# Attention phases reordered to k, q, v, with the layer-0 modulation tail and the next phase's second weight split moved around the norm boundary

A Trainium2 kernel in raw Bass, reviewed for correctness before it was run.

## The reference

~~~python
import math
import jax, jax.numpy as jnp
from jax import lax
import numpy as np
D_MODEL = 1024
BATCH = 1
SEQ = 256
DEPTH = 4
GRID_W = 64
CTX_LEN = 256
N_MIXERS = 3
N_HEADS = 16
HEAD_DIM = D_MODEL // N_HEADS
WIN_H = 8
WIN_W = 16
CONV_W = 3
POOL_WINDOWS = (2, 4, 8, 16)
N_POOL_GROUPS = len(POOL_WINDOWS)
POOL_GC = D_MODEL // N_POOL_GROUPS
D_FF = ((8 * D_MODEL // 3 + 255) // 256) * 256
N_MOD = 6
EPS = 1e-6
N_LAYERS_A = (DEPTH + 2) // 3
N_LAYERS_B = (DEPTH + 1) // 3
N_LAYERS_C = DEPTH // 3
kernel_name = "hybrid_natten_shortconv_pool_dit"
def rms_norm(x, g):
    xf = x.astype(jnp.float32)
    y = xf * lax.rsqrt(jnp.mean(xf * xf, axis=-1, keepdims=True) + EPS)
    return (y * g.astype(jnp.float32)).astype(x.dtype)
def modulate(h, shift, scale):
    return h * (1 + scale) + shift
def swiglu(h, w1, w3, w2):
    return (jax.nn.silu(h @ w1) * (h @ w3)) @ w2
def neighbourhood_attention(hx, hc, w_qkv, w_o, rpb, need_ctx_out):
    B, N, D = hx.shape
    L = hc.shape[1]
    rows = N // GRID_W
    kh = min(WIN_H, rows)
    scale = HEAD_DIM ** -0.5
    qkv = (hx @ w_qkv).reshape(B, rows, GRID_W, 3, N_HEADS, HEAD_DIM)
    q = qkv[:, :, :, 0] * scale
    k = qkv[:, :, :, 1]
    v = qkv[:, :, :, 2]
    qkv_c = (hc @ w_qkv).reshape(B, L, 3, N_HEADS, HEAD_DIM)
    q_c = qkv_c[:, :, 0] * scale
    k_c = qkv_c[:, :, 1]
    v_c = qkv_c[:, :, 2]
    qc = np.arange(GRID_W)[:, None]
    kc = np.arange(GRID_W)[None, :]
    col_start = np.clip(qc - WIN_W // 2, 0, GRID_W - WIN_W)
    col_mask = (kc >= col_start) & (kc < col_start + WIN_W)
    dc_idx = np.clip(kc - qc, -(WIN_W - 1), WIN_W - 1) + (WIN_W - 1)
    rpb_cols = rpb.astype(jnp.float32)[:, :, dc_idx]
    def row_block(r):
        start = jnp.clip(r - kh // 2, 0, rows - kh)
        k_band = lax.dynamic_slice_in_dim(k, start, kh, axis=1)
        v_band = lax.dynamic_slice_in_dim(v, start, kh, axis=1)
        q_r = lax.dynamic_index_in_dim(q, r, axis=1, keepdims=False)
        dr_idx = start + jnp.arange(kh) - r + (WIN_H - 1)
        bias = jnp.take(rpb_cols, dr_idx, axis=1).transpose(0, 2, 1, 3)
        s_lat = jnp.einsum('bqhd,brkhd->bhqrk', q_r, k_band).astype(jnp.float32) + bias[None]
        s_lat = jnp.where(col_mask[None, None, :, None, :], s_lat, -jnp.inf)
        s_lat = s_lat.reshape(B, N_HEADS, GRID_W, kh * GRID_W)
        s_ctx = jnp.einsum('bqhd,blhd->bhql', q_r, k_c).astype(jnp.float32)
        p = jax.nn.softmax(jnp.concatenate([s_lat, s_ctx], axis=-1), axis=-1).astype(v.dtype)
        o = jnp.einsum('bhqk,bkhd->bqhd', p[..., :kh * GRID_W],
                       v_band.reshape(B, kh * GRID_W, N_HEADS, HEAD_DIM))
        o = o + jnp.einsum('bhql,blhd->bqhd', p[..., kh * GRID_W:], v_c)
        return o
    o = lax.map(row_block, jnp.arange(rows))
    yx = o.transpose(1, 0, 2, 3, 4).reshape(B, N, D) @ w_o
    yc = None
    if need_ctx_out:
        s = jnp.einsum('blhd,bmhd->bhlm', q_c, k_c).astype(jnp.float32)
        p = jax.nn.softmax(s, axis=-1).astype(v_c.dtype)
        yc = jnp.einsum('bhlm,bmhd->blhd', p, v_c).reshape(B, L, D) @ w_o
    return yx, yc
def dwconv3_centred(u, w):
    up = jnp.pad(u, ((0, 0), (1, 1), (0, 0)))
    return up[:, :-2] * w[0] + up[:, 1:-1] * w[1] + up[:, 2:] * w[2]
def short_conv_mixer(h, w_in, conv_w, w_out):
    gb, gc, val = jnp.split(h @ w_in, 3, axis=-1)
    return (gb * dwconv3_centred(gc * val, conv_w)) @ w_out
def multiscale_pool_mixer(h, w_grp, ch_scale):
    B, N, D = h.shape
    hf = h.astype(jnp.float32)
    cs = jnp.concatenate([jnp.zeros((B, 1, D), jnp.float32), jnp.cumsum(hf, axis=1)], axis=1)
    t = np.arange(N)
    outs = []
    for g, win in enumerate(POOL_WINDOWS):
        lo = np.maximum(t - win // 2, 0)
        hi = np.minimum(t + win // 2, N)
        cnt = (hi - lo).astype(np.float32)
        sl = slice(g * POOL_GC, (g + 1) * POOL_GC)
        mean = (cs[:, hi, sl] - cs[:, lo, sl]) / cnt[None, :, None]
        outs.append(mean - hf[..., sl])
    pooled = jnp.stack(outs, axis=2).astype(h.dtype)
    y = jnp.einsum('bngc,gcd->bngd', pooled, w_grp).reshape(B, N, D)
    return y * ch_scale
def setup_inputs(seed: int = 0) -> dict:
    key = jax.random.key(seed)
    ks = jax.random.split(key, 20)
    D, F = D_MODEL, D_FF
    f32 = jnp.float32
    def nrm(k, shape, s):
        return jax.random.normal(k, shape, f32) * s
    return {
        "x": nrm(ks[0], (BATCH, SEQ, D), 1.0),
        "c": nrm(ks[1], (BATCH, D), 1.0),
        "ctx": nrm(ks[2], (BATCH, CTX_LEN, D), 1.0),
        "c_ctx": nrm(ks[3], (D,), 1.0),
        "adaln_w": nrm(ks[4], (DEPTH, D, N_MOD * D), 0.5 * D ** -0.5),
        "adaln_b": nrm(ks[5], (DEPTH, N_MOD * D), 0.02),
        "norm_mix_g": 1.0 + nrm(ks[6], (DEPTH, D), 0.05),
        "norm_ffn_g": 1.0 + nrm(ks[7], (DEPTH, D), 0.05),
        "ffn_w1": nrm(ks[8], (DEPTH, D, F), D ** -0.5),
        "ffn_w3": nrm(ks[9], (DEPTH, D, F), D ** -0.5),
        "ffn_w2": nrm(ks[10], (DEPTH, F, D), F ** -0.5),
        "na_w_qkv": nrm(ks[11], (N_LAYERS_A, D, 3 * D), D ** -0.5),
        "na_w_o": nrm(ks[12], (N_LAYERS_A, D, D), D ** -0.5),
        "na_rpb": nrm(ks[13], (N_LAYERS_A, N_HEADS, 2 * WIN_H - 1, 2 * WIN_W - 1), 0.2),
        "sc_w_in": nrm(ks[14], (N_LAYERS_B, D, 3 * D), D ** -0.5),
        "sc_conv_w": nrm(ks[15], (N_LAYERS_B, CONV_W, D), CONV_W ** -0.5),
        "sc_w_out": nrm(ks[16], (N_LAYERS_B, D, D), D ** -0.5),
        "pool_w": nrm(ks[17], (N_LAYERS_C, N_POOL_GROUPS, POOL_GC, POOL_GC), POOL_GC ** -0.5),
        "pool_scale": 1.0 + nrm(ks[18], (N_LAYERS_C, D), 0.1),
        "final_g": 1.0 + nrm(ks[19], (D,), 0.05),
    }
def reference(x, c, ctx, c_ctx, adaln_w, adaln_b, norm_mix_g, norm_ffn_g, ffn_w1, ffn_w3, ffn_w2,
              na_w_qkv, na_w_o, na_rpb, sc_w_in, sc_conv_w, sc_w_out, pool_w, pool_scale, final_g):
    silu_c = jax.nn.silu(c)
    silu_cc = jax.nn.silu(c_ctx)
    for layer in range(DEPTH):
        kind = layer % N_MIXERS
        j = layer // N_MIXERS
        need_ctx_out = layer < DEPTH - 1
        mx = jnp.split((silu_c @ adaln_w[layer] + adaln_b[layer])[:, None, :], N_MOD, axis=-1)
        mc = jnp.split(silu_cc @ adaln_w[layer] + adaln_b[layer], N_MOD, axis=-1)
        hx = modulate(rms_norm(x, norm_mix_g[layer]), mx[0], mx[1])
        if kind == 0 or need_ctx_out:
            hc = modulate(rms_norm(ctx, norm_mix_g[layer]), mc[0], mc[1])
        if kind == 0:
            yx, yc = neighbourhood_attention(hx, hc, na_w_qkv[j], na_w_o[j], na_rpb[j], need_ctx_out)
        elif kind == 1:
            yx = short_conv_mixer(hx, sc_w_in[j], sc_conv_w[j], sc_w_out[j])
            yc = short_conv_mixer(hc, sc_w_in[j], sc_conv_w[j], sc_w_out[j]) if need_ctx_out else None
        else:
            yx = multiscale_pool_mixer(hx, pool_w[j], pool_scale[j])
            yc = multiscale_pool_mixer(hc, pool_w[j], pool_scale[j]) if need_ctx_out else None
        x = x + mx[2] * yx
        hx = modulate(rms_norm(x, norm_ffn_g[layer]), mx[3], mx[4])
        x = x + mx[5] * swiglu(hx, ffn_w1[layer], ffn_w3[layer], ffn_w2[layer])
        if need_ctx_out:
            ctx = ctx + mc[2] * yc
            hc = modulate(rms_norm(ctx, norm_ffn_g[layer]), mc[3], mc[4])
            ctx = ctx + mc[5] * swiglu(hc, ffn_w1[layer], ffn_w3[layer], ffn_w2[layer])
    return rms_norm(x, final_g)
_drawn_inputs = setup_inputs
def setup_inputs(seed=0):
    import zlib
    import numpy as np
    out = dict(_drawn_inputs(seed))
    spreads = {}
    factors = {'na_rpb': 8.0}
    for name, (base, spread) in spreads.items():
        noise = np.random.default_rng([zlib.crc32(name.encode()), seed]).standard_normal(out[name].shape)
        drawn = base * np.exp(spread * noise) if base else spread * noise
        out[name] = __import__('jax').numpy.asarray(drawn.astype(out[name].dtype))
    for name, factor in factors.items():
        out[name] = (out[name] * factor).astype(out[name].dtype)
    return out
~~~

## The kernel before

This version passed the check below.

Parts that the change does not touch are left out, as marked.

~~~python
from contextlib import ExitStack
from typing import NamedTuple
import numpy as np
import concourse.bass as bass
from concourse import mybir
F32 = mybir.dt.float32
F32R = mybir.dt.float32r
ALU = mybir.AluOpType
ACT = mybir.ActivationFunctionType
AXX = mybir.AxisListType.X
P = 128
EPS = 1e-6
GRID_W = 64
WIN_W = 16
CONV_W = 3
POOL_WINDOWS = (2, 4, 8, 16)
N_MOD = 6
BIG = 3.0e38
UC = 256
AC = 512
PAD = 8
class Phase(NamedTuple):
    name: str
    layer: int
    units: int
    slabs: int
    tokens: int
    unit0: int
    fresh: bool = False
    ada_iters: int = 0
    ada_layer: int = 0
    ada_group: int = 0
    ada_unit0: int = 0
    chunk0: int = 0
    tile0: int = 0
def sections(ph):
    total = ph.units // 2
    cuts = sorted({0, min(ph.ada_iters, total), total - 1, total})
    for a, b in zip(cuts, cuts[1:]):
        yield a, b - a, a < ph.ada_iters, a == total - 1
def iterate(eng, first, count, body):
    if count == 1:
# ... lines 43 to 46 left out
def plan(kt, ff_tiles, depth, n_tok, n_lat):
    phases = []
    counts = {"unit": 0, "ada": 0, "chunk": 0}
    groups = N_MOD * kt * P // AC
    def add(name, layer, units, slabs, tokens, ada_iters=0, ada_layer=0, ada_group=0, chunks=0, **kw):
        phases.append(Phase(name, layer, units, slabs, tokens, counts["unit"], ada_iters=ada_iters,
                            ada_layer=ada_layer, ada_group=ada_group, ada_unit0=counts["ada"],
                            chunk0=counts["chunk"], **kw))
        counts["unit"] += units
        counts["ada"] += 2 * ada_iters
        counts["chunk"] += chunks
    wide = kt * P // UC
    half = (ff_tiles // 2 + 1) // 2 * 2
    for layer in range(depth):
        kind = layer % 3
        last = layer == depth - 1
        tok = n_lat if last else n_tok
        own = 2 if layer == 0 else 0
        if kind == 0:
            add("q", layer, wide, kt, tok, fresh=True, ada_iters=own, ada_group=4)
            add("k", layer, wide, kt, n_tok, ada_iters=own, ada_group=6)
            add("v", layer, wide, kt, n_tok, ada_iters=own, ada_group=8)
            add("wo", layer, wide, kt, tok, ada_iters=own, ada_group=10)
        elif kind == 1:
            add("conv", layer, 2 * wide, kt, tok, fresh=True)
            add("gateb", layer, wide, kt, tok, chunks=wide)
            add("scout", layer, wide, kt, tok)
        else:
            add("pool", layer, len(POOL_WINDOWS), kt // len(POOL_WINDOWS), tok, chunks=wide)
        nxt = 0 if last else 1
        tiles = (half, ff_tiles - half)
        per = [nxt * tiles[0] // 2, nxt * 2]
        per.append(nxt * (groups - sum(per)))
        add("up", layer, tiles[0], kt, tok, per[0], layer + 1, 0, tiles[0] // 2, fresh=True)
        add("down", layer, 2 * wide, tiles[0] // 2, tok, per[1], layer + 1, per[0])
        add("up", layer, tiles[1], kt, tok, per[2], layer + 1, per[0] + per[1], tiles[1] // 2,
            tile0=tiles[0])
        add("down", layer, 2 * wide, tiles[1] // 2, tok, tile0=tiles[0])
    return phases
def build(nc, x, c, ctx, c_ctx, adaln_w, adaln_b, norm_mix_g, norm_ffn_g, ffn_w1, ffn_w3, ffn_w2,
          na_w_qkv, na_w_o, na_rpb, sc_w_in, sc_conv_w, sc_w_out, pool_w, pool_scale, final_g, out):
    _, SEQ, D = x.shape
    CTX = ctx.shape[1]
    DEPTH = adaln_w.shape[0]
    FF = ffn_w1.shape[2]
    HEADS, DR, DC = na_rpb.shape[1:]
    KT = D // P
    TOK = SEQ + CTX
    ROWS = SEQ // GRID_W
    HD = D // HEADS
    SCALE = float(HD) ** -0.5
    FT = FF // P
    NC = N_MOD * KT
    AG = AC // P
    assert (SEQ, CTX, HD, DEPTH, DR // 2 + 1) == (256, 256, 64, 4, 8) and ROWS <= 8 and FF % UC == 0
    phases = plan(KT, FT, DEPTH, TOK, SEQ)
    following = dict(zip(range(len(phases)), phases[1:]))
    HALF = phases[[p.name for p in phases].index("up")].units
    place = [(nc.sbuf_base + 63) // 64 * 64]
# ... lines 106 to 130 left out
    PW = SEQ + 2 * PAD
# ... lines 132 to 135 left out
    PG = 2 * D // AC
# ... lines 137 to 140 left out
    TR = 6
# ... lines 142 to 171 left out
    pair = [nc.alloc_psum_tensor(f"pair{p}", [P, 2, 512], F32) for p in range(2)]
    sbank = [pair[0][:, 0, :], pair[0][:, 1, :], pair[1][:, 0, :], pair[1][:, 1, :]]
    ptb = [nc.alloc_psum_tensor(f"ptb{p}", [P, 512], F32) for p in range(2)]
    adap = nc.alloc_psum_tensor("adap", [P, 512], F32)
    ssp = nc.alloc_psum_tensor("ssp", [P, 512], F32)
# ... lines 177 to 179 left out
    V_B = 0
    V_GM = DEPTH * NC
    V_GF = V_GM + DEPTH * KT
    V_CW = V_GF + DEPTH * KT
    V_PS = V_CW + CONV_W * KT
    V_FG = V_PS + KT
    V_C = V_FG + KT
    V_END = V_C + 2 * KT
# ... lines 188 to 204 left out
    def sem(name):
        return nc.alloc_semaphore(name)
# ... lines 207 to 234 left out
    ATT = [layer for layer in range(DEPTH) if layer % 3 == 0]
    JOBS = {layer: (2 * SEQ // P if layer == DEPTH - 1 else 2 * TOK // P) for layer in ATT}
    JBASE = {layer: sum(KT * JOBS[m] for m in ATT if m < layer) for layer in ATT}
# ... lines 238 to 246 left out
    def pair_base(r):
        return (KT // 2) * (r - 1)
    def streams(r):
        return norm_tokens(r) // SEQ
    def stream_base(r):
        return sum(streams(q) for q in range(r))
    def h_base(r):
        return KT * sum(streams(q) for q in range(r) if not pools(q))
    def pools(r):
# ... lines 256 to 295 left out
    with nc.Block() as block:
# ... lines 297 to 352 left out
        def _(pool):
# ... lines 354 to 389 left out
            def widest_sums():
                r = [q for q in range(2 * DEPTH) if pools(q)][0]
                pool.wait_ge(hh_done, KT * stream_base(r + 1))
                pool.wait_ge(pads_ready, 1)
                window_sums(len(POOL_WINDOWS) - 1, nc.gpsimd, link).then_inc(sums_ready, 1)
            for a, layer in enumerate(ATT):
                J, B = JOBS[layer], JBASE[layer]
                def masks(j, start):
                    for par in range(2):
                        pool.wait_ge(bias_in[par], (j + (a * KT + 1)) * 16 * ROWS)
                        if not start:
                            pool.wait_ge(nm_done, j * J + (B - J + par * (J // 2) + 2))
                        elif a:
                            pool.wait_ge(nm_done, B)
                        nc.gpsimd.tensor_tensor(
                            biasm[:, par, :, :].rearrange("p q (r c) -> p (q r) c", c=GRID_W),
                            braw[:, par, :, :].rearrange("p q (r c) -> p (q r) c", c=GRID_W),
                            wide_mask, ALU.add).then_inc(bias_ready, 1)
                masks(0, True)
                with pool.Fori(1, KT) as j:
                    masks(j, False)
# ... lines 411 to 413 left out
        def _(pe):
            mm, tp = nc.tensor.matmul, nc.tensor.transpose
            def reduce_ada(ph, i):
                a = i * 2 + (ph.ada_unit0 + 1)
                pe.wait_ge(ada_ops, a * 8 + 8)
                for s in range(2):
                    for t in range(AG):
                        col = (i + ph.ada_group) * AG + (s * NC + t)
                        ins = mm(adap[:, bass.ds(col, 1)], acc[:, s, t * P:(t + 1) * P], ones[:, 0:1],
                                 start=True, stop=True)
                ins.then_inc(ada_reduced, 1)
            def source(ph, kt, par, n):
                if ph.name == "down":
                    t = par * ph.slabs + kt
                    return uhi[:, t, n], ulo[:, t, n]
                if ph.name == "scout":
                    return yhi[:, kt, n], ylo[:, kt, n]
                return hhi[:, kt, n], hlo[:, kt, n]
            def slab_wait(ph, i, par, kt):
                if ph.name == "k" and par == 0 and kt == 0:
                    pe.wait_ge(h_done, h_base(2 * ph.layer + 1))
                elif ph.name == "scout" and par == 0 and kt % 2 == 0:
                    pe.wait_ge(u_done, ph.chunk0 - KT // 2 + kt // 2 + 1)
                elif ph.name == "down" and (par * ph.slabs + kt) % 2 == 0 or ph.name == "down" and kt == 0:
                    chunks = (HALF if ph.tile0 == 0 else FT - HALF) // 2
                    pe.wait_ge(u_done, ph.chunk0 - chunks + (par * ph.slabs + kt) // 2 + 1)
            def ready(ph, i, par):
                n = i * 2 + (ph.unit0 + par)
                if ph.name == "pool":
                    pe.wait_ge(u_done, ph.chunk0 + 2 * i + par + 1)
                pe.wait_ge(lo_done, n + 1)
                if not (isinstance(i, int) and n < 2):
                    pe.wait_ge(drained[par], i + ph.unit0 // 2)
            def slab(ph, i, par, kt, n):
                for m in range(2):
                    ins = products(ph, i, par, kt, n, m, pair[par][:, m, n])
                return ins
# ... lines 451 to 457 left out
            def first_units(ph):
                r = 2 * ph.layer + (1 if ph.name == "up" else 0)
                for s in range(ph.tokens // SEQ):
                    for par in range(2):
                        if s == 0:
                            ready(ph, 0, par)
                        for kt in range(ph.slabs):
                            if par == 0:
                                pe.wait_ge(h_done, h_base(r) + s * KT + kt + 1)
                            ins = slab(ph, 0, par, kt, cols(s))
                        if s == ph.tokens // SEQ - 1:
                            ins.then_inc(pe_done, 1)
            def last_unit(ph, i):
# ... lines 471 to 478 left out
                sum_squares(norm_of(ph), 1)
            def unit(ph, i, par, start, reduced=None):
                ready(ph, i, par)
                out = pair[par]
                if ph.name == "v":
                    for tt in range(ph.tokens // P):
                        t = slice(tt * P, (tt + 1) * P)
                        o = out[:, tt // 2, tt % 2 * UC:(tt % 2 + 1) * UC]
                        for kt in range(ph.slabs):
                            mm(o, hhi[:, kt, t], whi[:, par, kt, :], start=kt == 0, stop=False)
                            mm(o, hlo[:, kt, t], whi[:, par, kt, :], start=False, stop=False)
                            ins = mm(o, hhi[:, kt, t], wlo[:, par, kt, :], start=False,
                                     stop=kt == ph.slabs - 1)
                        if reduced and tt == 0:
                            reduce_ada(*reduced)
                    ins.then_inc(pe_done, 1)
# ... lines 495 to 505 left out
            def sum_squares(r, s):
                pe.wait_ge(acc_done, 7 * (r + 1))
                mm(ssb[s], ones[:, :], acc2[:, 0, cols(s)], start=True, stop=False)
                mm(ssb[s], ones[:, :], acc2[:, 1, cols(s)], start=False, stop=False)
                pe.wait_ge(sq_done, KT * r + (KT - 1 + s if streams(r) == 2 else KT))
                for m in range(2):
                    ins = mm(ssb[s], ones[:, :], sq[:, m, cols(s)], start=False, stop=m == 1)
                ins.then_inc(ss_done, 1)
            def attention(layer):
                J, B = JOBS[layer], JBASE[layer]
                NJ = J * KT
# ... lines 517 to 521 left out
                def scores(t):
# ... lines 523 to 527 left out
                    mm(sbank[t % 4][:, TOK - w:TOK], qT[f, j, qt * P:(qt + 1) * P], kT[f, j, TOK - w:TOK],
                       start=True, stop=True).then_inc(s_done, 1)
                def turn(t):
                    _, qt = job(layer, t % J)
# ... lines 532 to 615 left out
            first_ada(3)
            pe.wait_ge(sd_done, 2)
            turn_ada(2)
            turn_ada(3)
            owed = None
            for ph in phases:
                if ph.name == "wo":
                    pe.wait_ge(ot_free, 2 * KT * (ATT.index(ph.layer) + 1))
                total = ph.units // 2
                cuts = sorted({0, 1, total - 1, total, min(ph.ada_iters + 1, total)})
                for first, end in zip(cuts, cuts[1:]):
                    def body(i):
                        if first == 0:
                            reduced = owed
                        else:
                            reduced = (ph, i - 1) if first <= ph.ada_iters else None
                        if ph.fresh and first == 0:
                            first_units(ph)
                            return
                        unit(ph, i, 0, first == 0, reduced)
                        if finals(ph) and streams(norm_of(ph)) == 2 and end == total and end - first == 1:
                            last_unit(ph, i)
                        else:
                            unit(ph, i, 1, first == 0)
                    iterate(pe, first, end - first, body)
                owed = (ph, total - 1) if ph.ada_iters == total else None
                if owed and ph.name in ("v", "wo"):
                    if ph.name == "wo":
                        pe.wait_ge(sd_done, stream_base(2))
                    reduce_ada(*owed)
                    owed = None
                if ph.name == "v":
                    attention(ph.layer)
                if finals(ph):
                    if streams(norm_of(ph)) == 1:
                        sum_squares(norm_of(ph), 0)
                    if norm_of(ph) < 2 * DEPTH:
                        keep_warm(12)
            for t in range(SEQ // P):
                for kt in range(KT):
                    if t == 0:
                        pe.wait_ge(t_done, KT * stream_base(2 * DEPTH) + kt + 1)
                    ins = tp(sbank[2 * t + kt // 4][:, kt % 4 * P:(kt % 4 + 1) * P],
                             fin[:, kt, t * P:(t + 1) * P], ident[:, :])
                ins.then_inc(fin_tr, 1)
        @block.scalar
        def _(act):
            go = nc.scalar.activation
            def split_hi(ph, i, par):
                n = i * 2 + (ph.unit0 + par)
                act.wait_ge(raw_in[par], (i + (ph.unit0 // 2 + 1)) * 16)
                if not (isinstance(i, int) and n < 2):
                    act.wait_ge(pe_done, n - 1)
                go(whi[:, par, 0:ph.slabs, :], raw[:, par, 0:ph.slabs, :], ACT.Copy).then_inc(hi_done, 1)
            def square(r, i, m, n):
                if not (isinstance(i, int) and i == 0):
                    act.wait_ge(acc_done, i * 2 + (7 * r + m))
                elif r:
                    act.wait_ge(ss_done, stream_base(r))
                go(sq[:, m, 0:n], xT[:, i * 2 + m, 0:n], ACT.Square).then_inc(sq_done, 1)
            def last_squares(r, s):
                act.wait_ge(acc_done, 7 * (r + 1))
                for m in range(2):
                    ins = go(sq[:, m, cols(s)], xT[:, KT - 2 + m, cols(s)], ACT.Square)
                    if m or streams(r) == 1:
                        ins.then_inc(sq_done, 1)
            def drain(ph, i, par):
# ... lines 683 to 686 left out
                if ph.name in ("q", "k"):
# ... lines 688 to 697 left out
                    ins.then_inc(drained[par], 1)
                elif ph.name == "v":
                    act.wait_ge(pe_done, nn + 1)
                    go(vt[:, :, bass.ds(u * UC, UC)],
                       pair[par][:, :, :].rearrange("p a (b c) -> p (a b) c", c=UC), ACT.Copy)\
                        .then_inc(drained[par], 1)
                elif ph.name == "up" and par == 0:
                    act.wait_ge(pe_done, nn + 1)
                    act.wait_ge(drained[1], i + ph.unit0 // 2)
                    go(gs[:, :, 0:n], src, ACT.Silu).then_inc(drained[par], 1)
                elif ph.name == "conv" and par == 0:
                    act.wait_ge(pe_done, nn + 1)
                    act.wait_ge(drained[1], i + ph.unit0 // 2)
                    go(gs[:, :, 0:n], src, ACT.Copy).then_inc(drained[par], 1)
            def chunk_hi(dst, n, ready, count):
                act.wait_ge(ready, count)
                go(dst, tb[:, :, 0:n], ACT.Copy).then_inc(uhi_done, 1)
            def pool_hi(g):
                chunk_hi(hhi[:, 2 * g:2 * g + 2, :], TOK, tb_ready, g + 1)
            def root(r, s):
                act.wait_ge(ss_done, stream_base(r) + s + 1)
                if r:
                    act.wait_ge(t_done, KT * stream_base(r))
                go(rstd[:, cols(s)], ssb[s], ACT.Sqrt, bias=epst[:, 0:1], scale=1.0 / D)\
                    .then_inc(sd_done, 1)
            def norm(r, nxt):
                layer, mix = r // 2, r % 2 == 0
                if r == 2 * DEPTH:
                    return
                for s in range(streams(r)):
                    for kt in range(KT):
                        p = s * KT + kt
                        act.wait_ge(t_done, KT * stream_base(r) + p + 1)
                        b0 = (0 if mix else 3) * KT + kt
                        dst = hp[:, 2 * kt + s, PAD:PAD + SEQ] if pools(r) else hhi[:, kt, cols(s)]
                        go(dst, tr[:, p % TR, :], ACT.Identity, bias=modv[:, layer % 2, s, b0:b0 + 1])\
                            .then_inc(hh_done, 1)
                    if s == 0 and nxt:
                        split_hi(nxt, 0, 1)
            def attention(layer):
                J, B = JOBS[layer], JBASE[layer]
                a = ATT.index(layer)
                def exps(j, idx, start):
                    _, qt = job(layer, idx)
                    w = width(qt)
                    t = j * J + (B + idx)
                    act.wait_ge(nm_done, t + 1)
                    if not (start and idx < 4):
                        act.wait_ge(tr_done, t - 3)
                    if not start:
                        act.wait_ge(o_done, t - J + 1)
                    go(prob[:, idx % 4, 0:w], sbank[idx % 4][:, TOK - w:TOK], ACT.Exp,
                       bias=nmx[:, idx:idx + 1], accum_out=rsum[:, idx:idx + 1]).then_inc(p_done, 1)
                def copy_turned(j, idx, start):
                    _, qt = job(layer, idx)
                    t = j * J + (B + idx)
                    act.wait_ge(tr_done, t + 1)
                    if not (start and idx < 2):
                        act.wait_ge(pv_done, t - 1)
                    go(ptsb[:, idx % 2, 0:width(qt)], ptb[idx % 2][:, 0:width(qt)], ACT.Copy)\
# ... lines 758 to 764 left out
                def tile(j, start):
                    for idx in range(J):
                        exps(j, idx, start)
                        if idx:
                            copy_turned(j, idx - 1, start)
                        elif not start:
                            copy_turned(j - 1, J - 1, False)
                        if idx == 1 and not start:
                            out_hi(j - 1)
                tile(0, True)
                with act.Fori(1, KT) as j:
                    tile(j, False)
# ... lines 777 to 788 left out
                    act.wait_ge(arow_out, g - 1)
                go(arow[0:2, g % 2, :], ptb[g % 2][0:2, :], ACT.Copy).then_inc(arow_done, 1)
            for kt in range(KT):
                act.wait_ge(x_init, kt + 1)
                if kt < KT - 2:
                    square(0, kt // 2, kt % 2, TOK)
                if kt == KT // 2:
                    copy_rows(0)
            for s in range(2):
                last_squares(0, s)
            copy_rows(1)
            split_hi(phases[0], 0, 0)
            copy_rows(2)
            root(0, 0)
            root(0, 1)
            copy_rows(3)
            norm(0, phases[0])
            for k, ph in enumerate(phases):
                nxt = following.get(k)
                if finals(ph) or ph.name == "v":
                    go(preload[:, k:k + 1], epst[:, 0:1], ACT.Exp if ph.name == "v" else ACT.Sqrt)
                for first, count, ada, last in sections(ph):
                    def body(i):
                        for par in range(2):
                            drain(ph, i, par)
                            if not last:
                                split_hi(ph, i + 1, par)
                            elif nxt and not (finals(ph) and par == 1):
                                split_hi(nxt, 0, par)
                            if ph.name == "pool" and not last:
                                pool_hi(i * 2 + par + 2)
                            if ph.name == "up" and par == 1:
# ... lines 821 to 825 left out
                            if finals(ph):
                                if last and par == 1:
                                    continue
                                elif ph.name != "down":
                                    q = i * 2 + par
                                elif par == 1:
                                    q = i
                                else:
                                    continue
                                r = norm_of(ph)
                                act.wait_ge(xt_done, q + pair_base(r) + 1)
                                square(r, q, 0, ph.tokens)
                                act.wait_ge(drained[par], i + (ph.unit0 // 2 + 1))
                                square(r, q, 1, ph.tokens)
                    iterate(act, first, count, body)
                if ph.name == "v":
                    attention(ph.layer)
                if finals(ph):
                    r = norm_of(ph)
                    for s in range(streams(r)):
                        if s == 0 and streams(r) == 2:
                            act.wait_ge(xt_done, pair_base(r + 1))
                        else:
                            act.wait_ge(drained[1], (ph.unit0 + ph.units) // 2)
                        last_squares(r, s)
                        root(r, s)
                    norm(r, nxt)
                    if pools(r):
                        for g in range(2):
                            pool_hi(g)
            for t in range(SEQ // P):
                act.wait_ge(fin_tr, t + 1)
                for b in range(2):
                    go(fout[:, t, b * 512:(b + 1) * 512], sbank[2 * t + b], ACT.Copy).then_inc(fin_ev, 1)
        @block.vector
        def _(dve):
            links = [0]
            def link(ins):
                links[0] += 1
                ins.then_inc(chain_s, 1)
                dve.wait_ge(chain_s, links[0])
            tt, ts, stt = nc.vector.tensor_tensor, nc.vector.tensor_scalar, nc.vector.scalar_tensor_tensor
            def split_lo(ph, i, par):
                n = i * 2 + (ph.unit0 + par)
                dve.wait_ge(hi_done, n + 1)
                tt(wlo[:, par, 0:ph.slabs, :], raw[:, par, 0:ph.slabs, :],
                   whi[:, par, 0:ph.slabs, :].bitcast(F32), ALU.subtract).then_inc(lo_done, 1)
            def ada(ph, i, par):
                a = i * 2 + (ph.ada_unit0 + par)
                dve.wait_ge(ada_in[par], (i + (ph.ada_unit0 // 2 + 1)) * 16)
                if par == 0 and not (isinstance(i, int) and a < 2):
                    dve.wait_ge(ada_reduced, i + ph.ada_unit0 // 2)
                for k in range(4):
                    for s in range(2):
# ... lines 880 to 884 left out
                        else:
                            dve.wait_ge(ada_ops, a * 8 + (o - 1))
                            ins = stt(out=acc[:, s, :], in0=src, scalar=w, in1=acc[:, s, :],
                                      op0=ALU.mult, op1=ALU.add)
                        ins.then_inc(ada_ops, 1)
            def take_mod(layer, part0, part1, extra=None):
                c0, c1 = part0 * KT, part1 * KT
                for s in range(2):
                    ins = tt(modv[:, layer % 2, s, c0:c1], adap[:, s * NC + c0:s * NC + c1],
                             vecs[:, V_B + layer * NC + c0:V_B + layer * NC + c1], ALU.add)
                link(ins)
            def chunk_lo(chunk, hi, lo, n):
                dve.wait_ge(uhi_done, chunk + 1)
                tt(lo, tb[:, :, 0:n], hi.bitcast(F32), ALU.subtract).then_inc(u_done, 1)
            def residual(ph, i, par, q, last_sum):
                part = 5 if ph.name == "down" else 2
                for m in range(2):
                    for s in range(ph.tokens // SEQ):
# ... lines 903 to 912 left out
            def last_residual(ph):
                part = 5 if ph.name == "down" else 2
                if ph.name == "down":
                    dve.wait_ge(drained[0], (ph.unit0 + ph.units) // 2)
                for s in range(2):
                    if s == 0:
                        dve.wait_ge(half_done, norm_of(ph))
                    else:
                        dve.wait_ge(pe_done, ph.unit0 + ph.units)
                    for m in range(2):
                        t = KT - 2 + m
# ... lines 924 to 928 left out
            def add_squares(r, q, n):
                for m in range(2):
                    dve.wait_ge(sq_done, q * 2 + (KT * r + m + 1))
                    dve.wait_ge(acc_done, q * 2 + (7 * r + m + 1))
                    tt(acc2[:, m, 0:n], acc2[:, m, 0:n], sq[:, m, 0:n], ALU.add).then_inc(acc_done, 1)
            def start_squares(r):
                if r:
                    dve.wait_ge(ss_done, stream_base(r))
                nc.vector.memset(acc2[:, :, :], 0.0).then_inc(acc_done, 1)
            def scales(r):
# ... lines 939 to 947 left out
            def reciprocal(r, s):
                dve.wait_ge(sd_done, stream_base(r) + s + 1)
                link(nc.vector.reciprocal(rstd[:, cols(s)], rstd[:, cols(s)]))
            def norm(r, nxt):
                layer, mix = r // 2, r % 2 == 0
                base = KT * stream_base(r)
                pieces = KT * streams(r)
                def scaled(p):
                    s, kt = p // KT, p % KT
                    if p >= TR and r < 2 * DEPTH:
                        if pools(r):
                            dve.wait_ge(hh_done, base + p - TR + 1)
                        else:
                            dve.wait_ge(h_done, h_base(r) + p - TR + 1)
                    final = r == 2 * DEPTH
                    stt(out=fin[:, kt, :] if final else tr[:, p % TR, :], in0=xT[:, kt, cols(s)],
                        scalar=vecs[:, V_FG + kt:V_FG + kt + 1] if final else moda[:, s, kt:kt + 1],
                        in1=rstd[:, cols(s)], op0=ALU.mult, op1=ALU.mult).then_inc(t_done, 1)
                def low(p):
# ... lines 967 to 969 left out
                    stt(out=hlo[:, kt, cols(s)], in0=tr[:, p % TR, :],
                        scalar=modv[:, layer % 2, s, c0:c0 + 1],
                        in1=hhi[:, kt, cols(s)].bitcast(F32), op0=ALU.add, op1=ALU.subtract)\
                        .then_inc(h_done, 1)
                for p in range(pieces + 1):
                    if p < pieces and p != KT:
# ... lines 976 to 1004 left out
            def attention(layer):
                J, B = JOBS[layer], JBASE[layer]
# ... lines 1007 to 1059 left out
            def drain(ph, i, par):
                n = ph.tokens
                nn = i * 2 + (ph.unit0 + par)
                if ph.name == "up" and par == 1:
                    dve.wait_ge(drained[0], i + (ph.unit0 // 2 + 1))
                    if not (isinstance(i, int) and i + ph.chunk0 == 0):
                        dve.wait_ge(u_done, i + ph.chunk0)
                    dve.wait_ge(pe_done, nn + 1)
                    tt(tb[:, :, 0:n], gs[:, :, 0:n], pair[1][:, :, 0:n], ALU.mult).then_inc(drained[1], 1)
                elif ph.name == "gateb":
                    dve.wait_ge(conv_ops, 6 * KT // 2)
                    dve.wait_ge(u_done, i * 2 + (ph.chunk0 + par))
                    dve.wait_ge(pe_done, nn + 1)
                    tt(tb[:, :, 0:n], cv[:, bass.ds((i * 2 + par) * 2, 2), 0:n], pair[par][:, :, 0:n], ALU.mult)\
                        .then_inc(drained[par], 1)
                elif ph.name == "conv" and par == 1:
                    dve.wait_ge(drained[0], i + (ph.unit0 // 2 + 1))
                    dve.wait_ge(pe_done, nn + 1)
                    if not (isinstance(i, int) and i == 0):
                        dve.wait_ge(conv_ops, i * 6)
                    tt(tb[:, :, 0:n], gs[:, :, 0:n], pair[1][:, :, 0:n], ALU.mult).then_inc(drained[1], 1)
                    dve.wait_ge(drained[1], i + (ph.unit0 // 2 + 1))
                    o = 0
                    for tap, (d0, s0) in ((1, (0, 0)), (0, (1, 0)), (2, (0, 1))):
                        w = SEQ - (tap != 1)
                        for m in range(2):
# ... lines 1086 to 1090 left out
                            else:
                                dve.wait_ge(conv_ops, i * 6 + (o - 1))
                                ins = stt(out=dst, in0=src, scalar=wt, in1=dst, op0=ALU.mult, op1=ALU.add)
                            ins.then_inc(conv_ops, 1)
                            o += 1
                elif ph.name in ("wo", "scout", "pool"):
                    dve.wait_ge(pe_done, nn + 1)
                    residual(ph, i, par, i * 2 + par, True)
                elif ph.name == "down":
                    dve.wait_ge(pe_done, nn + 1)
                    dve.wait_ge(drained[1 - par], i + (ph.unit0 // 2 + par))
                    residual(ph, i, par, i, par == 1 and finals(ph))
            start_squares(0)
            for kt in range(KT):
                dve.wait_ge(xtr_done, kt + 1)
                nc.vector.tensor_copy(xT[:, kt, :], sbank[kt % 4]).then_inc(x_init, 1)
                if kt % 2 and kt < KT - 1:
                    add_squares(0, kt // 2, TOK)
            split_lo(phases[0], 0, 0)
            reciprocal(0, 0)
            dve.wait_ge(vecs_done, 1)
            dve.wait_ge(arow_out, PG)
            take_mod(0, 0, 2)
            scales(0)
            norm(0, phases[0])
            for k, ph in enumerate(phases):
                nxt = following.get(k)
                if finals(ph):
                    start_squares(norm_of(ph))
                split_last = finals(ph) and streams(norm_of(ph)) == 2
                if ph.name == "down" and ph.tile0 and ph.layer < DEPTH - 1:
                    dve.wait_ge(ada_reduced, ph.ada_unit0 // 2)
                    take_mod(ph.layer + 1, 0, N_MOD)
                for first, count, with_ada, last in sections(ph):
                    def body(i):
                        for par in range(2):
                            if with_ada:
                                ada(ph, i, par)
                            if last and par == 1 and split_last:
                                last_residual(ph)
                            else:
                                drain(ph, i, par)
                            if ph.name == "gateb":
                                q = i * 2 + par
                                t = bass.ds(q * 2, 2)
                            if not last:
                                split_lo(ph, i + 1, par)
                            elif nxt and not (finals(ph) and par == 1):
                                split_lo(nxt, 0, par)
                            if ph.name == "pool" and not last:
                                pooled_tiles(ph, i * 2 + par + 2)
                            if ph.name == "up" and par == 1:
# ... lines 1143 to 1146 left out
                            if finals(ph):
                                if ph.name != "down":
                                    if not (last and par == 1):
                                        add_squares(norm_of(ph), i * 2 + par, ph.tokens)
                                elif par == 1 and not last:
                                    add_squares(norm_of(ph), i, ph.tokens)
                    iterate(dve, first, count, body)
                if ph.name == "v":
                    if ph.ada_iters:
                        dve.wait_ge(ada_reduced, ph.ada_unit0 // 2 + ph.ada_iters)
                        take_mod(0, 2, 5)
                    attention(ph.layer)
                if finals(ph):
                    r = norm_of(ph)
                    pooled = pools(r)
                    if pooled:
                        nl = r // 2
                        for s in range(2):
                            ins = tt(pgate[:, s, :], modv[:, nl % 2, s, 2 * KT:3 * KT],
                                     vecs[:, V_PS:V_PS + KT], ALU.mult)
                        nc.vector.memset(hp[:, :, 0:PAD], 0.0)
                        nc.vector.memset(hp[:, :, PAD + SEQ:PW], 0.0).then_inc(pads_ready, 1)
                    scales(r)
                    reciprocal(r, 0)
                    norm(r, nxt)
                    if ph.name == "wo" and ph.ada_iters:
                        dve.wait_ge(ada_reduced, ph.ada_unit0 // 2 + ph.ada_iters)
                        take_mod(0, 5, 6)
                    if pooled:
                        pooled_tiles(following[k], 0)
                        pooled_tiles(following[k], 1)
_INS = ["x", "c", "ctx", "c_ctx", "adaln_w", "adaln_b", "norm_mix_g", "norm_ffn_g", "ffn_w1", "ffn_w3",
        "ffn_w2", "na_w_qkv", "na_w_o", "na_rpb", "sc_w_in", "sc_conv_w", "sc_w_out", "pool_w",
        "pool_scale", "final_g"]
def kernel(**inputs):
    import numpy as _np
    import concourse.bacc as _bacc
    from concourse import mybir as _mybir
    from concourse.bass_utils import run_bass_kernel_spmd as _run
    nc = _bacc.Bacc("TRN2", target_bir_lowering=False, num_devices=1)
    arrays, args = {}, []
    for name in _INS:
        a = _np.ascontiguousarray(inputs[name])
        arrays[f"in_{name}_dram"] = a
        args.append(nc.dram_tensor(f"in_{name}_dram", a.shape, _mybir.dt.from_np(a.dtype), kind="ExternalInput").ap())
    shape = inputs["x"].shape
    args.append(nc.dram_tensor("out_0_dram", shape, _mybir.dt.float32, kind="ExternalOutput").ap())
# ... lines 1194 to 1197 left out
~~~

## The change

The change shortens the stretch between phases in which the TensorEngine waits for a norm. Running k before q lets the fresh phase use both token streams as soon as they are normalised, so the separate `h_done` wait for k disappears. The last adaLN half-step of layer 0's `wo` moves behind the norm on VectorE, its reduction moves behind the first units of `up`, and gate part 5 is picked up only when the first `down` needs it. ScalarE splits the next phase's second weight tile before the final root instead of inside the norm.

~~~diff
--- before.py
+++ after.py
@@ -62,10 +62,10 @@
         last = layer == depth - 1
         tok = n_lat if last else n_tok
         own = 2 if layer == 0 else 0
         if kind == 0:
-            add("q", layer, wide, kt, tok, fresh=True, ada_iters=own, ada_group=4)
-            add("k", layer, wide, kt, n_tok, ada_iters=own, ada_group=6)
+            add("k", layer, wide, kt, n_tok, fresh=True, ada_iters=own, ada_group=4)
+            add("q", layer, wide, kt, tok, ada_iters=own, ada_group=6)
             add("v", layer, wide, kt, n_tok, ada_iters=own, ada_group=8)
             add("wo", layer, wide, kt, tok, ada_iters=own, ada_group=10)
         elif kind == 1:
             add("conv", layer, 2 * wide, kt, tok, fresh=True)
@@ -429,11 +429,9 @@
                 if ph.name == "scout":
                     return yhi[:, kt, n], ylo[:, kt, n]
                 return hhi[:, kt, n], hlo[:, kt, n]
             def slab_wait(ph, i, par, kt):
-                if ph.name == "k" and par == 0 and kt == 0:
-                    pe.wait_ge(h_done, h_base(2 * ph.layer + 1))
-                elif ph.name == "scout" and par == 0 and kt % 2 == 0:
+                if ph.name == "scout" and par == 0 and kt % 2 == 0:
                     pe.wait_ge(u_done, ph.chunk0 - KT // 2 + kt // 2 + 1)
                 elif ph.name == "down" and (par * ph.slabs + kt) % 2 == 0 or ph.name == "down" and kt == 0:
                     chunks = (HALF if ph.tile0 == 0 else FT - HALF) // 2
                     pe.wait_ge(u_done, ph.chunk0 - chunks + (par * ph.slabs + kt) // 2 + 1)
@@ -630,19 +628,19 @@
                         else:
                             reduced = (ph, i - 1) if first <= ph.ada_iters else None
                         if ph.fresh and first == 0:
                             first_units(ph)
+                            if reduced:
+                                reduce_ada(*reduced)
                             return
                         unit(ph, i, 0, first == 0, reduced)
                         if finals(ph) and streams(norm_of(ph)) == 2 and end == total and end - first == 1:
                             last_unit(ph, i)
                         else:
                             unit(ph, i, 1, first == 0)
                     iterate(pe, first, end - first, body)
                 owed = (ph, total - 1) if ph.ada_iters == total else None
-                if owed and ph.name in ("v", "wo"):
-                    if ph.name == "wo":
-                        pe.wait_ge(sd_done, stream_base(2))
+                if owed and ph.name == "v":
                     reduce_ada(*owed)
                     owed = None
                 if ph.name == "v":
                     attention(ph.layer)
@@ -719,9 +717,9 @@
                 if r:
                     act.wait_ge(t_done, KT * stream_base(r))
                 go(rstd[:, cols(s)], ssb[s], ACT.Sqrt, bias=epst[:, 0:1], scale=1.0 / D)\
                     .then_inc(sd_done, 1)
-            def norm(r, nxt):
+            def norm(r):
                 layer, mix = r // 2, r % 2 == 0
                 if r == 2 * DEPTH:
                     return
                 for s in range(streams(r)):
@@ -731,10 +729,8 @@
                         b0 = (0 if mix else 3) * KT + kt
                         dst = hp[:, 2 * kt + s, PAD:PAD + SEQ] if pools(r) else hhi[:, kt, cols(s)]
                         go(dst, tr[:, p % TR, :], ACT.Identity, bias=modv[:, layer % 2, s, b0:b0 + 1])\
                             .then_inc(hh_done, 1)
-                    if s == 0 and nxt:
-                        split_hi(nxt, 0, 1)
             def attention(layer):
                 J, B = JOBS[layer], JBASE[layer]
                 a = ATT.index(layer)
                 def exps(j, idx, start):
@@ -800,10 +796,11 @@
             split_hi(phases[0], 0, 0)
             copy_rows(2)
             root(0, 0)
             root(0, 1)
+            split_hi(phases[0], 0, 1)
             copy_rows(3)
-            norm(0, phases[0])
+            norm(0)
             for k, ph in enumerate(phases):
                 nxt = following.get(k)
                 if finals(ph) or ph.name == "v":
                     go(preload[:, k:k + 1], epst[:, 0:1], ACT.Exp if ph.name == "v" else ACT.Sqrt)
@@ -847,10 +844,12 @@
                             act.wait_ge(xt_done, pair_base(r + 1))
                         else:
                             act.wait_ge(drained[1], (ph.unit0 + ph.units) // 2)
                         last_squares(r, s)
+                        if s == streams(r) - 1 and nxt:
+                            split_hi(nxt, 0, 1)
                         root(r, s)
-                    norm(r, nxt)
+                    norm(r)
                     if pools(r):
                         for g in range(2):
                             pool_hi(g)
             for t in range(SEQ // P):
@@ -1117,15 +1116,18 @@
                 nxt = following.get(k)
                 if finals(ph):
                     start_squares(norm_of(ph))
                 split_last = finals(ph) and streams(norm_of(ph)) == 2
+                if ph.name == "down" and ph.layer == 0 and not ph.tile0:
+                    dve.wait_ge(ada_reduced, KT)
+                    take_mod(0, 5, 6)
                 if ph.name == "down" and ph.tile0 and ph.layer < DEPTH - 1:
                     dve.wait_ge(ada_reduced, ph.ada_unit0 // 2)
                     take_mod(ph.layer + 1, 0, N_MOD)
                 for first, count, with_ada, last in sections(ph):
                     def body(i):
                         for par in range(2):
-                            if with_ada:
+                            if with_ada and not (last and par == 1 and split_last):
                                 ada(ph, i, par)
                             if last and par == 1 and split_last:
                                 last_residual(ph)
                             else:
@@ -1168,11 +1170,10 @@
                         nc.vector.memset(hp[:, :, PAD + SEQ:PW], 0.0).then_inc(pads_ready, 1)
                     scales(r)
                     reciprocal(r, 0)
                     norm(r, nxt)
-                    if ph.name == "wo" and ph.ada_iters:
-                        dve.wait_ge(ada_reduced, ph.ada_unit0 // 2 + ph.ada_iters)
-                        take_mod(0, 5, 6)
+                    if ph.ada_iters == ph.units // 2:
+                        ada(ph, ph.ada_iters - 1, 1)
                     if pooled:
                         pooled_tiles(following[k], 0)
                         pooled_tiles(following[k], 1)
 _INS = ["x", "c", "ctx", "c_ctx", "adaln_w", "adaln_b", "norm_mix_g", "norm_ffn_g", "ffn_w1", "ffn_w3",
~~~

## The check

The check is the build for the chip, then a run in the instruction-level simulator with its race detector on. The run must end, and the outputs must be finite and agree with the reference within bounds. The ways it can end:

A. it passes
B. a data race: two accesses to the same memory (SBUF, PSUM or DRAM) that nothing orders, a PSUM bank conflict among them
C. a semaphore race: a wait that different increments can meet, or an increment or clear that is not ordered with a wait and can change what the wait sees
D. deadlock or hang: instructions wait on each other for ever, whether the build finds the cycle, the simulator stops, or the run times out
E. NaN or inf turns up in an output or on the way
F. wrong values: finite, but they differ from the reference by more than the check allows
G. a read of memory that was never written or still holds another tile's data, or an access out of bounds
H. the build refuses the kernel: no space, an operand or instruction that the hardware rules do not allow, or a check of the builder such as low-precision accumulation
I. the chip stops the program with an error

## The review, before the run

Numbers used: KT=8, FT=22, so `up` has 12 then 10 units. Layer 0's k, q, v and `wo` each run two ada iterations. The first `up` runs six, the first `down` two and the second `up` four. `ada_unit0` is 0, 4, 8, 12, 16, 28, 32.

**k before q.** k now has `fresh=True` and 512 tokens, so `first_units` waits on `h_base(r) + s * KT + kt + 1` for both streams. PE runs in order, so q and v inherit that wait, also in layer 3 where q has 256 tokens. Dropping the k branch of `slab_wait` is safe. Ada groups 4 and 6 stay in order. The weight-load code is not shown; it is safe if it selects by `ph.name`.

**Early `split_hi(nxt, 0, 1)`.** It needs `pe_done >= nxt.unit0`. With two streams, ScalarE has already waited for the final `drained[1]`, which VectorE gives after the last `pe_done`. With one stream the same wait stands. `sum_squares(r, 1)` needs `last_squares(r, 1)`, issued before the split. There is no cycle, and `hi_done` keeps its order. At start-up n=1 skips the `pe_done` wait.

**Deferred `ada(wo, 1, 1)`.** The VectorE order is norm, this ada (`ada_ops` reaches 128), then `ada(up, 0, 0)`, which waits `ada_reduced >= 8`. PE runs `first_units(up)`, which needs only the norm and the weight splits, then `reduce_ada(wo, 1)`, which waits for 128. That closes without a cycle. `acc` is not overwritten in between. A hang would need the unseen loader to queue ada (up,0,1) ahead of raw (up,0,1).

**Dropped `sd_done` wait.** The old wait suggests that one `ssb` half shares a bank with `adap`. The new reduction follows all of `h_done`, which follows both reciprocals and so both roots. It is still ordered.

**Values of part 5.** `take_mod(0, 5, 6)` reads `adap` columns 40..47 and 88..95, groups 10 and 11. `ada_reduced >= KT` covers their eighth reduction. The first `up` overwrites only groups 0..5, so the numbers are intact. The first use of part 5 is the `down` residual, after `link`.

**The `adap` bank at the start of the first `down`.** This place deserves the least trust. `up` has `ada_iters == total == 6`, so PE carries `owed = (up, 5)` into `unit(down, 0, 0)`. There `reduce_ada` waits only for `ada_ops >= 27*8+8 = 224`, which VectorE supplied in `ada(up, 5, 1)`, before `drain(up, 5, 1)`. It writes columns 20..23 and 68..71 and raises `ada_reduced` to 14.

VectorE meanwhile reaches `dve.wait_ge(ada_reduced, KT)`. That has been true since the start of the first `up`; the last real wait was 13, in `ada(up, 5, 0)`. It then reads `adap`. The wait for 14 comes only in `ada(down, 0, 0)`, after the read.

Nothing orders this PE write and this VectorE read in either direction. The `u_done` waits of the par-0 unit concern chunks finished before `take_mod`. The bytes differ, but `adap` is one 2 KiB bank and both accesses span all partitions. The Trainium skill's "PSUM — Partial Sum Buffer" says that a TensorE write and a VectorE read of one bank and quadrant collide even at disjoint columns.

Before the change the same `take_mod` sat after `wo`'s norm. The next reduction then needed `ada_ops` from ada work issued after the read, so the two were ordered. The other visible `take_mod` calls keep that alternation. Waiting for `ph.ada_unit0 // 2` (14) would restore it here.

The remaining doubt is whether the detector judges PSUM by bank or by byte. The old `sd_done` guard, and `products` taking an explicit output, suggest that banks already mattered.

Shapes, dtypes and space are unchanged. No new unwritten read or non-finite path appears.

A 0.24, B 0.60, C 0.02, D 0.07, E 0.01, F 0.03, G 0.01, H 0.01, I 0.01

Forecast: B

## The result

The version failed with a data race.

~~~text
PsumBankConflict: PSUM bank conflict (core 0): DVE READ(adap) and the earlier PE WRITE(adap) both use PSUM bank 6, partitions 0-31, and nothing orders them: the earlier instruction is PE instruction #2512 and engine DVE is only synchronized with PE instructions through #2485. Two engines may not access one 2048-byte PSUM bank within the same 32-partition quadrant at the same time, reads included and whether or not their bytes overlap (here partitions 0-127 on PE and 0-127 on DVE): the bank is one single-ported RAM per partition and the hardware does not arbitrate. On trn2 the NEFF runs to completion and NRT reports TRAINIUM_NC_ERROR_TYPE_PSUM_COLLISION (NRT_EXEC_COMPLETED_WITH_ERR, code 1004), a colliding read can return corrupted data and a colliding Activation or DVE write is mostly dropped; measured for every pairing of a PE write, an Activation read or write and a DVE read or write in one block, clean across quadrants and across banks. Order the two with a semaphore wait, or put them on different banks. (neuron-cc's scheduler fences such pairs, in a pass concourse does not run; Tile serializes the accesses to each PSUM bank.)
Prior Instruction I-4068 :  PE Matmult out=[dt.float32@adap_set+22:[[512, 128], [1, 1]]] in=[dt.float32@ones_87_set:[[128, 128], [1, 1]], dt.float32@acc_56_set+256:[[1024, 128], [1, 128]]] start_tensor_calc=True stop_tensor_calc=True tile_size=(128, 128) tile_position=(0, 0) 
Current Instruction I-14466 : DVE TensorTensor wait:S[ada_reduced]>=8 out=[dt.float32@modv_94_set+40:[[192, 128], [1, 8]]] in=[dt.float32@adap_set+40:[[512, 128], [1, 8]], dt.float32@vecs_92_set+40:[[384, 128], [1, 8]]] op=AluOpType.add 
~~~

## The repair

A later version passed the same check. Against the failing version:

~~~diff
--- before.py
+++ after.py
@@ -1111,21 +1111,18 @@
             dve.wait_ge(arow_out, PG)
             take_mod(0, 0, 2)
             scales(0)
             norm(0, phases[0])
             for k, ph in enumerate(phases):
                 nxt = following.get(k)
                 if finals(ph):
                     start_squares(norm_of(ph))
                 split_last = finals(ph) and streams(norm_of(ph)) == 2
-                if ph.name == "down" and ph.layer == 0 and not ph.tile0:
-                    dve.wait_ge(ada_reduced, KT)
-                    take_mod(0, 5, 6)
                 if ph.name == "down" and ph.tile0 and ph.layer < DEPTH - 1:
                     dve.wait_ge(ada_reduced, ph.ada_unit0 // 2)
                     take_mod(ph.layer + 1, 0, N_MOD)
                 for first, count, with_ada, last in sections(ph):
                     def body(i):
                         for par in range(2):
                             if with_ada and not (last and par == 1 and split_last):
                                 ada(ph, i, par)
                             if last and par == 1 and split_last:
@@ -1146,18 +1143,21 @@
                                 chunk_lo(i + ph.chunk0, uhi[:, t, 0:ph.tokens], ulo[:, t, 0:ph.tokens], ph.tokens)
                             if ph.name == "gateb":
                                 chunk_lo(q + ph.chunk0, yhi[:, t, :], ylo[:, t, :], ph.tokens)
                             if finals(ph):
                                 if ph.name != "down":
                                     if not (last and par == 1):
                                         add_squares(norm_of(ph), i * 2 + par, ph.tokens)
                                 elif par == 1 and not last:
                                     add_squares(norm_of(ph), i, ph.tokens)
+                    if ph.name == "up" and ph.layer == 0 and not ph.tile0 and last:
+                        dve.wait_ge(ada_reduced, ph.ada_unit0 // 2 + ph.ada_iters - 1)
+                        take_mod(0, 5, 6)
                     iterate(dve, first, count, body)
                 if ph.name == "v":
                     if ph.ada_iters:
                         dve.wait_ge(ada_reduced, ph.ada_unit0 // 2 + ph.ada_iters)
                         take_mod(0, 2, 5)
                     attention(ph.layer)
                 if finals(ph):
                     r = norm_of(ph)
                     pooled = pools(r)
~~~

## Which parts matter

Each of these was run through the same check:

- only the part of the repair at lines 1120 to 1122 (from `if ph.name == "down" and ph.layer == 0 and not ph.tile0:`) of the failing version: read memory that it had not written, or went out of bounds ("RuntimeError: Attempt to read data for sbuf tensor modv_94 (id: 51) accessed memory that's uninitialized")
- only the part of the repair at lines 1155 to 1155 (from `iterate(dve, first, count, body)`) of the failing version: failed with a data race, as before

## Why

**The lines.** The change removes `take_mod(0, 5, 6)` from after `wo`'s norm and puts it at the head of the first `down` phase, behind `dve.wait_ge(ada_reduced, KT)`. KT is 8, so the wait names the eighth reduction, the last one that writes the groups of part 5 for layer 0. That is enough for the values but not for the bank.

**Which write it meets.** `reduce_ada` writes column `(i + ph.ada_group) * AG + (s * NC + t)`, with AG = 4 and NC = 48. The tool names `adap_set+22` and `acc_56_set+256`, so s = 0, t = 2 and the group is 5.

Up to that point in the kernel two reductions write group 5: (k, 1), which is the second reduction, and (up, 5) of the first `up`, which is the fourteenth. A wait for 8 already covers the second, so the unordered write is (up, 5).

**How they meet.**
1. FT is 22, so the first `up` has 12 units and 6 trips, with `ada_iters` 6 and `ada_unit0` 16. Its reductions are numbers 9 to 14.
2. In trip 5, `ada(up, 5, 0)` waits `ada_reduced >= 5 + 8 = 13`. `ada(up, 5, 1)` then brings `ada_ops` to 224.
3. PE holds `owed = (ph, total - 1)` and issues the fourteenth reduction inside `unit(down, 0, 0)`. It waits for `27 * 8 + 8 = 224` on `ada_ops`, which has been met since trip 5.
4. VectorE finishes `up` and enters `down`. Its wait for 8 was met long before, so it reads `adap` columns 40 to 47.

Nothing makes the reduction wait for the read, and nothing makes the read wait for the reduction. The columns differ, but `adap` is a single bank and both accesses span partitions 0 to 127. The tool reports that pair, with `S[ada_reduced]>=8` on the read.

**What the repair does.** It deletes the three lines at `down`. It takes the modulation before the last section of the first `up`, behind `ph.ada_unit0 // 2 + ph.ada_iters - 1`, which is 13. `sections` cuts the six trips into 0–4 and 5, so the read sits just before trip 5.

Reductions 1 to 13 have then completed. The fourteenth needs `ada_ops` from `ada(up, 5, ...)`, which VectorE issues only after `link(ins)` at the end of `take_mod` has waited for the read. The read is ordered on both sides, so this cures the fault rather than hiding it. The wait adds no cycle. PE issues reduction 13 in `unit(up, 5, 0)`, and VectorE supplied its weight split and its `ada_ops` in trip 4.

**What the part runs decide.** The deletion alone reads unwritten `modv`, because the `down` residual uses part 5 and nothing else writes it for layer 0. The addition alone races as before, because the old read remains at the head of `down`. Both halves are needed: the repair moves the read.

The k-before-q order, the early `split_hi`, the deferred `ada(wo, 1, 1)` and the dropped `sd_done` wait are all still present in the passing version.

**Not settled.** Keeping the old place but waiting for `ph.ada_unit0 // 2` (14 there) should also order the pair, since the fifteenth reduction needs `ada_ops` issued later. This is not run. The runs do not show how often the two accesses would actually overlap in time.

## On a chip

Yes, if the two accesses overlap in time: the Trainium skill's "PSUM — Partial Sum Buffer" reports that a TensorE write and a VectorE read in one bank and quadrant raise `PSUM_COLLISION` (status 1004), even at disjoint columns, and that the read can return wrong data. Wrong values here would enter the layer-0 gate of the feed-forward residual. Nothing shown tells whether the overlap would occur on a given run.

## The review in hindsight

The review was right in letter and cause. The deciding step was to number the reductions and set each `adap` read against the next write. It found that `ada_ops` already allowed the fourteenth while the read was held only by 8: "Nothing orders this PE write and this VectorE read in either direction." The tool's column 22 lies in the range 20..23 that it gave.

One real flaw is the weight left on A, 0.24, for the doubt "whether the detector judges PSUM by bank or by byte". The check as stated counts a PSUM bank conflict among the data races. The skill page it cited says that disjoint columns of one bank collide. The two hints it used against that doubt, the old `sd_done` guard and the explicit output of `products`, are weaker than either.

Its proposed wait for 14 is sound by reading but was not run. The repair that passed chose the earlier gap, between reductions 13 and 14.

## What to carry to other kernels

When a PSUM read is moved to a later point, list every access by another engine to that bank between the old place and the new one, whatever columns it touches. A semaphore threshold that proves the wanted columns are written does not keep other writes away. The read also needs to follow the last such access before it and to hold back the next one. A threshold that was met long before the instruction is reached orders nothing recent.
